# A change to a kernel

A Trainium2 kernel in raw Bass. Each change is traced through the code before it is run; then its result is given, and at the end why.

## The inputs

From the reference program:

~~~python
D_MODEL = 1024
BATCH = 1
SEQ = 512
DEPTH = 1
ATTN_WIDTH = D_MODEL // 2
ATTN_HEAD_DIM = 64
ATTN_QK_DIM = ATTN_HEAD_DIM // 2
ATTN_HEADS = ATTN_WIDTH // ATTN_HEAD_DIM
POOL_WIDTH = D_MODEL // 4
POOL_WINDOWS = (2, 4, 8, 16)
POOL_GROUPS = len(POOL_WINDOWS)
POOL_GROUP_DIM = POOL_WIDTH // POOL_GROUPS
CONV_WIDTH = D_MODEL // 4
CONV_GROUPS = 4
CONV_K = 3
MIX_WIDTH = ATTN_WIDTH + POOL_WIDTH + CONV_WIDTH
IN_WIDTH = 3 * ATTN_WIDTH + POOL_WIDTH + 3 * CONV_WIDTH
D_FF = ((8 * D_MODEL // 3 + 255) // 256) * 256
Q_BLOCK = 128
EPS = 1e-6
HEAD_DIM = 64
NA_HEADS = 8
NB_HEADS = 8
NB_KV_HEADS = 2
GRID_W = 64
NA_KH_MAX = 8
NA_KW = 16
WIN = 128
BLOCK = 128
ROPE_THETA = 10000.0
D_FF_2 = 2816
WIDTH_A = NA_HEADS * HEAD_DIM
WIDTH_BQ = NB_HEADS * HEAD_DIM
WIDTH_BKV = NB_KV_HEADS * HEAD_DIM
D_IN = 3 * WIDTH_A + WIDTH_BQ + 2 * WIDTH_BKV + 2 * D_MODEL
_drawn_inputs = setup_inputs
def setup_inputs(seed=0):
    out = dict(first_inputs(seed))
    for name, value in second_inputs(seed + 1).items():
        if name != "x":
            out[name + "_2"] = value
    return out
def setup_inputs(seed=0):
    import zlib
    import numpy as np
    out = dict(_drawn_inputs(seed))
    spreads = {}
    factors = {'lambda_q1': 8.0,
     'lambda_k1': 8.0,
     'lambda_q2': 5.505,
     'lambda_k2': 8.0,
     'ffn1_norm_2': 6.576,
     'mix_norm_2': 8.0,
     'na_rpb_2': 8.0,
     'sink_logit_2': 8.0,
     'ffn2_norm_2': 19.583,
     'final_norm_2': 7.539}
    for name, (base, spread) in spreads.items():
        noise = np.random.default_rng([zlib.crc32(name.encode()), seed]).standard_normal(out[name].shape)
        drawn = base * np.exp(spread * noise) if base else spread * noise
        out[name] = __import__('jax').numpy.asarray(drawn.astype(out[name].dtype))
    for name, factor in factors.items():
        out[name] = (out[name] * factor).astype(out[name].dtype)
    return out
~~~

## The kernel

This version passes the check below. Parts that the changes do not touch are left out, as marked.

~~~python
from contextlib import ExitStack, contextmanager
import concourse.bass as bass
import numpy as np
from concourse import mybir
P = 128
T = 512
D = 1024
KD = D // P
TT = T // P
FF = 2816
KF = FF // P
HALF = KF // 2
H = 8
DQ1 = 32
DH = 64
# ... lines 16 to 23 left out
KIND = [0, 1, 1, 2]
# ... lines 25 to 37 left out
ROW_OF, _at = {}, 0
for _name, _rows in VECTORS:
    ROW_OF[_name] = _at
# ... lines 41 to 44 left out
def constants():
# ... lines 46 to 60 left out
    half = DH // 2
# ... lines 62 to 79 left out
def repeat(eng, times, slopes):
    before = [(c, c.n, s) for c, s in slopes]
    with eng.Fori(0, times) as i:
        for c, _, s in before:
            c.i, c.slope = i, s
        yield i
    for c, n, s in before:
        assert c.n - n == s, (c.n - n, s)
        c.n, c.i = n + s * times, None
def program(nc, ins, out):
    ctx = ExitStack()
    with ctx:
        def sem(name):
            return ctx.enter_context(nc.semaphore(name))
        BASE = 16512
        LINE, PAGE = 64, 2048
        END = nc.sbuf_usable_end
        area = {"at": BASE}
        def place(name, shape, dt=F32, at=None):
            size = int(np.prod(shape[1:])) * BYTES
            size += -size % LINE
            where = area["at"] if at is None else at
            if at is None:
                area["at"] += size
                assert area["at"] <= END, (name, area["at"], END)
            return nc.alloc_sbuf_tensor_at(name, list(shape), dt, offset=where)
# ... lines 106 to 113 left out
        ident = place("ident", [P, P])
        turn_m = place("turn_m", [P, P])
        rows = place("rows", [P, P])
        vcol = place("vcol", [P, P])
# ... lines 118 to 123 left out
        rcol = place("rcol", [P, 16])
# ... lines 125 to 129 left out
        rsub = place("rsub", [P, 32])
        ms2 = place("ms2", [P, 4])
        area["at"] += -area["at"] % PAGE
# ... lines 133 to 138 stand in the diff
        w_hi = place("w_hi", [P, 2, HALF * P], F32R)
        w_lo = place("w_lo", [P, 2, HALF * P], F32R)
        sub8 = place("sub8", [P, 4])
        lamrow = place("lamrow", [P, 200])
        area["at"] += -area["at"] % PAGE
        acc = place("acc", [P, 2, T])
        sq = place("sq", [P, 2, 2, T])
        rs = place("rs", [P, T])
        rs_half = place("rs_half", [P, T])
        rs_fin = place("rs_fin", [P, T])
        OVER = area["at"]
        BIG_SIZE = 2 * KF * T * BYTES
        BIG = END - BIG_SIZE
        BIG -= BIG % PAGE
        BIG_END = BIG + BIG_SIZE
        eps = small[:, 0:1]
        mean_d = small[:, 1:2]
# ... lines 156 to 160 left out
        (hid_hi, hid_lo), _ = region(BIG, BIG_END, [("hid_hi", [P, KF, T], F32R), ("hid_lo", [P, KF, T], F32R)])
        (t_gate, t_silu, t_hid), _ = region(OVER, BIG, [(n, [P, T], F32) for n in ("t_gate", "t_silu", "t_hid")])
# ... lines 163 to 193 left out
        ya_lo = place("ya_lo", [P, 4, T], F32R, BIG2 + size4)
        m_hi = place("m_hi", [P, KD, T], F32R, BIG2 + 2 * size4)
        yb_hi = place("yb_hi", [P, 4, T], F32R, BIG2 + 4 * size4)
# ... lines 197 to 203 stand in the diff
        near_rows = nc.dram_tensor("near_rows", (P, H * DR * SPAN), F32, kind="Internal").ap()
        v_rows = nc.dram_tensor("v_rows", (T, T), F32, kind="Internal").ap()
        S_V, S_Q0, S_MIX1 = 0, 4, 6
        S_SIDE, S_OUT1 = 20, 28
        S_GU = [36, 96, 206]
        S_DN = [80, 140, 250]
# ... lines 210 to 237 left out
        filled = [sem(f"bank_filled{b}") for b in range(8)]
        emptied = [sem(f"bank_emptied{b}") for b in range(8)]
# ... lines 240 to 248 left out
        squared, summed = sem("squared"), sem("summed")
        cols_set, scale_set, root2 = sem("cols_set"), sem("scale_set"), sem("root2")
# ... lines 251 to 253 left out
        x_new = sem("x_new")
# ... lines 255 to 258 left out
        o_final, tok_set = sem("o_final"), [sem("tok_set0"), sem("tok_set1")]
        scored2, summed2, branch_set, t_set = sem("scored2"), sem("summed2"), sem("branch_set"), sem("t_set")
        dve_step, pool_step = sem("dve_step"), sem("pool_step")
        SQUARES = {"out1": 0, "down0": 8, "down1": 24, "out2": 32, "down2": 40}
        NEW_X = {"out1": 0, "down0": 8, "down1": 16, "out2": 24, "down2": 32}
        SUM0 = 2
        GEN = {"proj1": 0, "y": 1, "ffn0": 2, "ffn1": 3, "mix2": 4, "ffn2": 5}
        bank, before, full, free_at = {}, {}, {}, {}
        last_turn, n_full, n_free = {}, [0] * 8, [0] * 8
        def plan(name, b, complete=None, read=None):
            if complete is None:
                n_full[b] += 1
                complete = (filled[b], n_full[b])
            if read is None:
                n_free[b] += 1
                read = (emptied[b], n_free[b])
            bank[name], before[name], full[name], free_at[name] = b, last_turn.get(b), complete, read
            last_turn[b] = name
        def plan_slab(name, b, s, read=None):
# ... lines 278 to 309 left out
        def plan_scale(name, nth, two=False):
            plan(("sum", name), 6)
            if name == "ffn0":
                plan(("scale", name), 7, read=(scaled_x, KD))
            elif two:
                plan(("scale", name), 7)
                plan(("scale2", name), 6, read=(scale_set, nth))
            else:
                plan(("scale", name), 7, read=(scale_set, nth))
        def plan_ffn(f):
            for n in range(KF):
                m, s = KF * f + n + 1, S_GU[f] + 2 * n
                plan_slab(("gate", f, n), 4 if n == 0 else 0, s, (gate_scaled, m - KF) if f else (gate_act, m))
# ... lines 323 to 329 stand in the diff
            plan_slab(("out1", n), 4 + n % 2, S_OUT1 + n, (x_new, NEW_X["out1"] + n + 1))
        plan_scale("ffn0", 0)
        plan_ffn(0)
        plan_scale("ffn1", 1, two=True)
# ... lines 334 to 339 left out
        plan("kb_turn", 6)
# ... lines 341 to 346 left out
        for u in range(UN2):
            for j in range(2):
                plan(("s2", u, j), 2 * (u % 2) + j)
                plan(("t2", u, j), 4 + j)
        for g in range(UN2 // 4):
            plan(("o2", g), 6)
        for s_ in range(S_MIX2 + 1, S_MERGE):
            plan_slab(("slab", s_), 7, s_)
        for n in range(KD):
            plan_slab(("gb", n), 0, S_MERGE + 2 * n, (sb_set, n + 1))
            plan(("a", n), 1, read=(branch_set, 2 * n + 1))
            plan_slab(("b", n), 2, S_MERGE + 2 * n + 1, (branch_set, 2 * n + 2))
        for n in range(KD):
# ... lines 360 to 370 stand in the diff
        def slot_of(n, i=None, step=1):
            return bass.ds(n if i is None else i * step + n, 1)
        N_CONSTS = 16
# ... lines 374 to 394 left out
        def wait_filled(eng, name, n=None, i=None, step=1):
            key = name if n is None else (*name, n)
            s_, v = full[key]
            if i is not None:
                v = along(lambda m: full[(*name, m)][1], n, i, step)
            eng.wait_ge(s_, v)
            return bank[key]
        def wait_emptied(eng, name):
            eng.wait_ge(*free_at[name])
# ... lines 404 to 415 left out
        def _(pe):
            def bank_of(name):
                return bank[name]
            def take(name, n=None, i=None, step=1):
                key = name if n is None else (*name, n)
                if i is not None:
                    key = (*name, n)
                    assert before[key] == (*name, n - step)
                    pe.wait_ge(free_at[key][0], along(lambda m: free_at[(*name, m)][1], n - step, i, step))
                elif before[key] is not None:
                    pe.wait_ge(*free_at[before[key]])
                return bank[key]
# ... lines 428 to 433 left out
            def await_slab(s, i=None, step=1):
                pe.wait_ge(w_ready, s + 1 if i is None else i * step + s + 1)
            def chunk(o, s, js, xs, ready=None, start=True, stop=True):
                last = None
                for n, (j, (b_hi, b_lo)) in enumerate(zip(js, xs)):
                    if ready is not None:
                        pe.wait_ge(ready[0], ready[1] + n + 1)
                    w = tile(s, j)
                    last = three(o, *w, b_hi, b_lo, start and n == 0, stop and n == len(js) - 1)
                return last
# ... lines 444 to 542 left out
            for t in range(UN1 + 1):
# ... lines 544 to 581 left out
                if u >= 0 and u % 2:
# ... lines 583 to 597 left out
                    last.then_inc(filled[b], 1)
# ... lines 599 to 604 left out
            sub_sums(3).then_inc(filled[b], 1)
            side_chunk(5)
            pe.wait_ge(sub_scaled, 1)
            for c in range(4):
# ... lines 609 to 614 left out
                last.then_inc(filled[b], 1)
                if c < 2:
                    side_chunk(6 + c)
            for n in range(KD):
                await_slab(S_OUT1 + n)
                b = take(("out1", n))
                chunk(psum[:, b, :], S_OUT1 + n, range(4), hs[0:4], (h_ready, 8 * GEN["y"] + 4)).then_inc(w_used, 1)
            def out_proj(key, s0, xs, js, ready):
                def two(n0, i=None):
                    for n in (n0, n0 + 1):
                        await_slab(s0 + n, i, 2)
                        b = take((key,), n, i, 2)
                        chunk(psum[:, b, :], s0 + n, js, xs, ready).then_inc(w_used, 1)
# ... lines 628 to 633 left out
            def token_sums(name, phase, kinds=1):
                pe.wait_ge(summed, SUM0 + SQUARES[phase] + KD * kinds)
                b = take(("sum", name))
                for m in range(kinds):
                    for i in range(TT):
                        last = pe.matmul(psum[:, b, 4 * m + i:4 * m + i + 1], acc[:, m, P * i:P * i + P], mean_d,
                                         start=True, stop=True)
                last.then_inc(filled[b], 1)
            def spread(key, col, ready):
                pe.wait_ge(cols_set, ready)
# ... lines 644 to 647 left out
                last.then_inc(filled[b], 1)
            pe.wait_ge(*free_at[("sub", 3)])
            b = take(("sum", "ffn0"))
            for part_, ready in ((acc[:, 0, :], (summed, SUM0 + KD - 1)), (sq[:, 1, 0, :], (squared, KD))):
# ... lines 652 to 654 left out
                for i in range(TT):
                    last = pe.matmul(psum[:, b, i:i + 1], part_[:, P * i:P * i + P], mean_d,
                                     start=ready[0] is summed and i == 0, stop=ready[0] is squared, skip_group_check=True)
            last.then_inc(filled[b], 1)
            warm(6)
            spread(("scale", "ffn0"), 4, 1)
            warm(20)
            def ffn(f, sums, spreads):
                s0 = S_GU[f]
                h0 = 8 * GEN[f"ffn{f}"]
                def pair(n, i=None):
                    for key, sl in (("gate", 0), ("up", 1)):
                        await_slab(s0 + 2 * n + sl, i, 2)
                        b = take((key, f), n, i)
# ... lines 669 to 676 stand in the diff
                            b = take(("down", f), n, i, 2) if half == 0 else bank_of(("down", f, n))
                            ks = range(HALF * half, HALF * half + HALF)
                            chunk(psum[:, b, :], s, range(HALF), [(hid_hi[:, k, :], hid_lo[:, k, :]) for k in ks],
                                  (hid_ready, KF * f + HALF * half), half == 0, half == 1).then_inc(w_used, 1)
                def first_pair():
                    for n, key in enumerate(("gate", "up")):
                        await_slab(s0 + n)
                        take((key, 0, 0))
                    for k, n in sorted(((k, n) for k in range(KD) for n in range(2)), key=lambda p: p[0] + 2.5 * p[1]):
                        key = ("gate", "up")[n]
                        pe.wait_ge(h_ready, h0 + k + 1)
                        last = three(psum[:, bank_of((key, 0, 0)), :], *tile(s0 + n, k), *hs[k], k == 0, k == KD - 1)
# ... lines 689 to 694 left out
                pair(1)
                with repeat(pe, KF - 2, []) as i:
                    pair(2, i)
# ... lines 698 to 705 stand in the diff
                spread(("scale2", "ffn1"), 4, 3)
            ffn(1, lambda: token_sums("ffn1", "down0", 2), spreads_ffn1)
            for s in range(S_PROJ2, S_PROJ2 + 4):
                await_slab(s)
                for i in range(TT):
                    b = take(("va", i)) if s == S_PROJ2 else i
                    for j in range(2):
                        k = 2 * (s - S_PROJ2) + j
                        pe.wait_ge(h_ready, 8 * GEN["mix2"] + k + 1)
                        ts = slice(P * i, P * i + P)
                        ws = slice(T * j, T * j + T)
# ... lines 717 to 724 left out
            await_slab(s)
# ... lines 726 to 732 left out
            def rope_turn(name, src, n):
# ... lines 734 to 736 left out
                pe.matmul(psum[:, b, :], turn_m[:, :], src, start=True, stop=True).then_inc(filled[b], 1)
# ... lines 738 to 744 left out
            def weigh_values(g):
# ... lines 746 to 762 left out
                last.then_inc(filled[b], 1)
            for t in range(UN2 + 2):
                if t < UN2:
# ... lines 766 to 774 left out
                    for j in range(2):
# ... lines 776 to 783 left out
                        pe.matmul(psum[:, b, 0:width2(t)], q_, k_, start=True, stop=True).then_inc(filled[b], 1)
# ... lines 785 to 795 left out
                if 0 <= u < UN2:
                    for j in range(2):
# ... lines 798 to 802 left out
                        last.then_inc(filled[b], 1)
            wait_emptied(pe, ("o2", UN2 // 4 - 1))
            ab = [(ya_hi[:, k, :], ya_lo[:, k, :]) for k in range(4)], [(yb_hi[:, k, :], yb_lo[:, k, :]) for k in range(4)]
            def gates(n, i=None):
                await_slab(S_MERGE + 2 * n, i, 2)
                b = take(("gb",), n, i)
                chunk(psum[:, b, :], S_MERGE, range(KD), hs).then_inc(w_used, 1)
                await_slab(S_MERGE + 2 * n + 1, i, 2)
                b = take(("a",), n, i)
                chunk(psum[:, b, :], S_MERGE + 1, range(0, 4), ab[0]).then_inc(filled[b], 1)
                b = take(("b",), n, i)
                chunk(psum[:, b, :], S_MERGE + 1, range(4, 8), ab[1]).then_inc(w_used, 1)
            gates(0)
            with repeat(pe, KD - 1, []) as i:
# ... lines 817 to 832 stand in the diff
                sp.dma_start(x_tok[:, i, :], ins["x"][0, P * i:P * i + P, :]).then_inc(x_landed, 16)
            def ada_half(h):
                for k in range(KD):
                    dst, src = (v.rearrange("p (m d) -> p m d", m=2)[:, :, T * h:T * h + T]
                                for v in (ada_w[:, k, :], ins["w_ada"][0, P * k:P * k + P, 0:2 * D]))
# ... lines 838 to 872 left out
            def ffn(f, w_gate, w_up, w_down):
# ... lines 874 to 878 left out
                down = w_down.rearrange("(k p) n -> p k n", p=P)
# ... lines 880 to 928 left out
        def _(act):
# ... lines 930 to 991 left out
            def exps(t, j):
# ... lines 993 to 995 left out
                for m in range(2):
                    at = 2 * j + m
                    act.activation(p1[:, t % 2, j, m, :], p1[:, t % 2, j, m, :], ACT.Exp,
                                   bias=quad[:, t % 2, 4 + at:5 + at], scale=-(2.0 ** -(2 * c + j + 1)),
# ... lines 1000 to 1070 left out
            for c in range(4):
                split_high(S_SIDE + 6 + c)
                act.wait_ge(y_set, c + 1)
                act.activation(h_hi[:, c, :], k1[:, c, :], ACT.Identity).then_inc(h_high, 1)
            def wait_summed(phase, n, i, kinds=1):
                v = SUM0 + SQUARES[phase] + kinds * (n - 1)
                act.wait_ge(summed, v if i is None else i * 2 * kinds + v)
            def square(n, i, m=0, scale=1.0):
                act.activation(sq[:, n % 2, m, :], x[:, slot_of(n, i, 2), :], ACT.Square, scale=scale).then_inc(squared, 1)
            def col_of(name, n, i, step):
                return vcol[:, slot_of(ROW_OF[name] + n, i, step)]
            def wait_new(phase, n, i, step):
                v = NEW_X[phase] + n + 1
                act.wait_ge(x_new, v if i is None else i * step + v)
# ... lines 1085 to 1093 left out
            def out_chunks(phase, s0, col):
                def pair(n0, i=None):
                    for n in (n0, n0 + 1):
                        wait_summed(phase, n, i)
                        split_high(s0 + n + 1, i, 2)
                        wait_new(phase, n, i, 2)
# ... lines 1100 to 1104 left out
            def root(name):
                b = wait_filled(act, ("sum", name))
                act.activation(rcol[:, 0:4], psum[:, b, 0:4], ACT.Sqrt, bias=eps).then_inc(emptied[b], 1)
# ... lines 1108 to 1114 left out
            def ffn(f, between, down, last=False):
                s0 = S_GU[f]
                def pair(n, i=None):
# ... lines 1118 to 1125 left out
                    else:
                        v = KF * (f - 1) + n + 1
                        act.wait_ge(gate_scaled, v if i is None else i + v)
                        act.activation(t_silu[:, :], t_gate[:, :], ACT.Silu).then_inc(gate_act, 1)
# ... lines 1130 to 1133 left out
                    act.activation(hid_hi[:, slot_of(n, i), :], t_hid[:, :], ACT.Identity).then_inc(hid_high, 1)
                pair(0)
                with repeat(act, KF - 2, []) as i:
                    pair(1, i)
                pair(KF - 1)
                def down_pair(n0, i=None):
                    for n in (n0, n0 + 1):
                        s = S_DN[f] + 2 * n
                        wait_summed(f"down{f}", n, i, 2 if f == 0 else 1)
# ... lines 1143 to 1152 stand in the diff
                square(n, i)
                square(n, i, 1, col_of("g_final", n, i, 2))
            ffn(0, lambda: None, down0)
            def scale_ffn1():
                b = wait_filled(act, ("sum", "ffn1"))
                act.activation(ms2[:, :], psum[:, b, 4:8], ACT.Identity)
                root("ffn1")
                act.wait_ge(root2, 1)
                act.activation(rcol[:, 0:4], rcol[:, 12:16], ACT.Sqrt, bias=eps).then_inc(root2, 1)
# ... lines 1162 to 1170 left out
            act.wait_ge(cols_set, 4)
            for i in range(TT):
                b = wait_filled(act, ("va", i))
                act.activation(va[:, i, :], psum[:, b, :], ACT.Identity, scale=rcol[:, 4 + i:5 + i]).then_inc(emptied[b], 1)
# ... lines 1175 to 1178 left out
            last.then_inc(emptied[b], 1)
            for s in range(S_QB, S_QB + 5):
                split_high(s)
            for t in range(UN2 + 3):
                if t < UN2:
# ... lines 1184 to 1187 left out
                    for j in range(2):
                        if not windowed:
                            wait_emptied(act, ("s2", t, j))
                        act.activation(p2[:, t % 2, j, 0:w], p2[:, t % 2, j, 0:w], ACT.Exp, bias=st[:, j:j + 1],
                                       scale=-1.0, accum_out=st[:, 2 + j:3 + j]).then_inc(expd2, 1)
# ... lines 1193 to 1195 left out
                if 0 <= u < UN2:
                    for j in range(2):
# ... lines 1198 to 1202 left out
                        last.then_inc(emptied[b], 1)
# ... lines 1204 to 1212 left out
            def gates(n, i=None):
# ... lines 1214 to 1220 left out
                act.activation(m_hi[:, slot_of(n, i), :], t_m[:, :], ACT.Identity).then_inc(m_high, 1)
            split_high(S_MERGE + 1)
            with repeat(act, KD - 1, []) as i:
# ... lines 1224 to 1226 left out
            def down2(n, i):
                wait_new("down2", n, i, 2)
                square(n, i)
# ... lines 1230 to 1241 stand in the diff
            def done(ins_):
                ins_.then_inc(dve_step, 1)
                steps.n += 1
                dve.wait_ge(dve_step, steps.now())
            for at, value in ((cact_wide[:, :, :], 0.0), (eps, EPS), (mean_d, 1.0 / D), (one_col, 1.0), (small[0:DH, 12:13], 1.0 / DH),
# ... lines 1247 to 1250 left out
            for k in range(KD):
                if k == 4:
                    b = wait_filled(dve, "vectors")
                    dve.tensor_copy(vcol[:, 0:N_ROWS], psum[:, b, 0:N_ROWS]).then_inc(emptied[b], 1)
                b = wait_filled(dve, ("x", k))
                dve.tensor_copy(x[:, k, :], psum[:, b, :]).then_inc(emptied[b], 1)
            wait_emptied(dve, "vectors")
            dve.wait_ge(x_root, 1)
            dve.reciprocal(rcol[:, 8:12], rcol[:, 4:8]).then_inc(x_normed, 1)
            def mod_group(j, n):
                b = wait_filled(dve, ("mod", j))
                dve.tensor_tensor(modc[:, KD * j:KD * j + n], psum[:, b, 0:n], vcol[:, KD * j:KD * j + n], ALU.add)\
                   .then_inc(emptied[b], 1)
                wait_emptied(dve, ("mod", j))
            def mod_scale(dst, at, g):
                dve.scalar_tensor_tensor(out=dst[:, :], in0=modc[:, at:at + KD], scalar=1.0,
                                         in1=vcol[:, ROW_OF[g]:ROW_OF[g] + KD], op0=ALU.add, op1=ALU.mult).then_inc(mod_set, 1)
            def mod_step(r):
# ... lines 1269 to 1275 left out
                else:
                    dve.wait_ge(mod_added, r)
                    dve.scalar_tensor_tensor(out=mod_acc, in0=row, scalar=cact[:, k:k + 1], in1=mod_acc, op0=ALU.mult,
                                             op1=ALU.add).then_inc(mod_added, 1)
# ... lines 1280 to 1284 left out
            def first_half(h):
                b = wait_filled(dve, ("rows", h))
                dve.tensor_copy(mod_rows[:, 2 * P * h:2 * P * h + 2 * P], psum[:, b, 0:2 * P]).then_inc(emptied[b], 1)
# ... lines 1288 to 1290 left out
                dve.tensor_tensor(modc[:, SC1 + 4 * h:SC1 + 4 * h + 4], psum[:, b, 4:8],
                                  vcol[:, SC1 + 4 * h:SC1 + 4 * h + 4], ALU.add).then_inc(emptied[b], 1)
                wait_emptied(dve, ("mod0", h))
                g = ROW_OF["g_mix"] + 4 * h
                dve.scalar_tensor_tensor(out=scale1[:, 4 * h:4 * h + 4], in0=modc[:, SC1 + 4 * h:SC1 + 4 * h + 4],
                                         scalar=1.0, in1=vcol[:, g:g + 4], op0=ALU.add, op1=ALU.mult).then_inc(mod_set, 1)
# ... lines 1297 to 1470 left out
            def token_scale(name):
                wait_emptied(dve, ("sum", name))
                dve.reciprocal(rcol[:, 4:8], rcol[:, 0:4]).then_inc(cols_set, 1)
            def take_scale(name, s):
                split_low(s)
                b = wait_filled(dve, ("scale", name))
                dve.tensor_copy(rs[:, :], psum[:, b, :]).then_inc(scale_set, 1)
                dve.wait_ge(*free_at[("scale", name)])
# ... lines 1479 to 1482 left out
            b = wait_filled(dve, ("scale", "ffn0"))
            for k in range(KD + 1):
# ... lines 1485 to 1489 left out
                if k:
# ... lines 1491 to 1493 left out
                    dve.scalar_tensor_tensor(out=h_lo[:, j, :], in0=x_scaled[:, j % 4, :],
                                             scalar=modc[:, SH2 + j:SH2 + j + 1], in1=h_hi[:, j, :].bitcast(F32),
                                             op0=ALU.add, op1=ALU.subtract).then_inc(h_ready, 1)
            def ffn(f, between, before_down, down, last=False):
                s0 = S_GU[f]
                def pair(n, i=None):
# ... lines 1500 to 1503 left out
                    if f:
                        b = wait_filled(dve, ("gate", f), n, i)
                        dve.tensor_tensor(t_gate[:, :], psum[:, b, :], rs[:, :], ALU.mult).then_inc(gate_scaled, 1)
# ... lines 1507 to 1518 left out
                if f == 0:
# ... lines 1520 to 1522 left out
                    with repeat(dve, KF - 2 - KD, []) as i:
                        pair(1 + KD, i)
                else:
                    with repeat(dve, KF - 2, []) as i:
# ... lines 1527 to 1529 left out
                def down_pair(n0, i=None):
                    for n in (n0, n0 + 1):
                        s = S_DN[f] + 2 * n
# ... lines 1533 to 1539 stand in the diff
            def down0(n, i):
                add_gated(("down", 0), "down0", n, i, GT2)
                next_low("down0", GEN["ffn1"], n, i, gff[:, slot_of(n, i, 2)])
            ffn(0, lambda: None, lambda: mod_group(GT2 // KD, KD), down0)
            def scale_ffn1():
                wait_emptied(dve, ("sum", "ffn1"))
                dve.reciprocal(rcol[:, 8:12], rcol[:, 0:4]).then_inc(cols_set, 1)
                dve.wait_ge(cols_set, 2)
                done(dve.tensor_tensor(rcol[:, 12:16], ms2[:, :], rcol[:, 8:12], ALU.mult))
                dve.tensor_tensor(rcol[:, 12:16], rcol[:, 12:16], rcol[:, 8:12], ALU.mult).then_inc(root2, 1)
                dve.wait_ge(root2, 2)
                done(dve.reciprocal(rcol[:, 4:8], rcol[:, 0:4]))
                dve.tensor_tensor(rcol[:, 4:8], rcol[:, 4:8], rcol[:, 8:12], ALU.mult).then_inc(cols_set, 1)
                split_low(S_GU[1] + 2)
                b = wait_filled(dve, ("scale", "ffn1"))
                dve.tensor_copy(rs_fin[:, :], psum[:, b, :]).then_inc(emptied[b], 1)
# ... lines 1556 to 1559 left out
            def add_scaled(name, phase, n, i):
                b = wait_filled(dve, name, n, i, 2)
                at = slot_of(n, i, 2)
                dve.tensor_tensor(t_gate[:, :], psum[:, b, :], rs_half[:, :], ALU.mult).then_inc(t_set, 1)
                v = {"down1": 0, "down2": KD}[phase] + n + 1
                dve.wait_ge(t_set, v if i is None else i * 2 + v)
                dve.tensor_tensor(x[:, at, :], t_gate[:, :], x[:, at, :], ALU.add).then_inc(x_new, 1)
                wait_new(phase, n, i, 2)
# ... lines 1568 to 1580 left out
            def embed(name, dst):
                b = wait_filled(dve, name)
                dve.tensor_tensor(z_t, psum[:, b, :], sin_sb[:, :], ALU.mult).then_inc(emptied[b], 1)
                done(dve.tensor_tensor(z_c, dst, cos_sb[:, :], ALU.mult))
                wait_emptied(dve, name)
                dve.tensor_tensor(dst, z_t, z_c, ALU.add).then_inc(roped, 1)
# ... lines 1587 to 1602 left out
            for t in range(UN2 + 3):
                if t >= 2 and t % 2 == 0 and t <= UN2:
                    j = t // 2 - 1
                    b = wait_filled(dve, ("slab", S_MIX2 + j))
                    if j < 8 and j % 2 == 0:
                        dve.tensor_tensor(in_blocks(qa[:, j // 2, :]), in_rows(psum[:, b, :]), in_rows(rs_q), ALU.mult)                           .then_inc(emptied[b], 1)
# ... lines 1609 to 1614 left out
                if 0 <= u < UN2:
# ... lines 1616 to 1620 left out
                    dve.reciprocal(st[:, 6:8], st[:, 2:4]).then_inc(recip2, 1)
# ... lines 1622 to 1625 left out
                if t < UN2:
# ... lines 1627 to 1630 left out
                    for j in range(2):
# ... lines 1632 to 1634 left out
                        if windowed:
                            off = P * (kts[0] - (i - 1))
                            bias = band[:, off:off + w]
                        else:
                            bias = near[:, c % 2, j, KIND[i], :]
                        dve.tensor_tensor_reduce(p2[:, t % 2, j, 0:w], psum[:, b, 0:w], bias, 1.0, 3e38, ALU.add, ALU.min,
                                                 st[:, j:j + 1]).then_inc(emptied[b], 1)
                    if windowed:
# ... lines 1643 to 1646 left out
                        dve.tensor_tensor(st[:, 8:10], st[:, 0:2], sink[:, c:c + 5:4], ALU.add).then_inc(scored2, 1)
# ... lines 1648 to 1651 left out
                if t == UN2 + 2 or t >= 7 and t % 4 == 3:
# ... lines 1653 to 1655 left out
                    if g < 4:
                        dve.tensor_tensor(yb_lo[:, g, :], psum[:, b, :], yb_hi[:, g, :].bitcast(F32), ALU.subtract)\
                           .then_inc(emptied[b], 1)
                    else:
                        dve.tensor_tensor(in_rows(ya_lo[:, g - 4, :]), in_blocks(psum[:, b, :]),
                                          in_rows(ya_hi[:, g - 4, :].bitcast(F32)), ALU.subtract).then_inc(emptied[b], 1)
            def merge(n, i=None):
# ... lines 1663 to 1672 left out
                dve.tensor_tensor(t_m[:, :], t_sa[:, :], t_sb[:, :], ALU.add).then_inc(merged, 1)
# ... lines 1674 to 1683 left out
            with repeat(dve, KD // 2, []) as i:
                for n in range(2):
# ... lines 1686 to 1688 left out
                    dve.tensor_tensor(x[:, at, :], psum[:, b:b + 1, :], x[:, at, :], ALU.add).then_inc(x_new, 1)
                    wait_new("out2", n, i, 2)
                    next_low("out2", GEN["ffn2"], n, i, col_of("ffn2_norm_2", n, i, 2))
            def scale_ffn2():
# ... lines 1693 to 1704 stand in the diff
            def done(ins_):
                ins_.then_inc(pool_step, 1)
                steps.n += 1
# ... lines 1708 to 1718 left out
            def window_sum(dst, src, reach, lo, hi):
                left, right = (1, 0) if reach == 0 else (reach, reach)
                done(pool.tensor_tensor(dst[:, lo:hi], src[:, lo - left:hi - left], src[:, lo + right:hi + right], ALU.add))
            for c, dst in ((1, pool_t), (0, pool_d)):
# ... lines 1723 to 1728 left out
                    window_sum(sb_, sa_, 4, 8, T + 8)
                for half in range(2):
                    r = slice(DH * half, DH * half + DH)
# ... lines 1732 to 1745 stand in the diff
                            pool.wait_ge(squared, i * 2 * kinds + v)
                            pool.tensor_tensor(acc[:, m, :], acc[:, m, :], sq[:, n, m, :], ALU.add).then_inc(summed, 1)
                            pool.wait_ge(summed, i * 2 * kinds + v + SUM0)
            wait_filled(pool, ("mod", SC2 // KD))
            pool.memset(acc[:, 0, :], 0.0).then_inc(summed, SUM0)
            pool.wait_ge(summed, SUM0)
            for n in range(KD - 1):
                pool.wait_ge(squared, n + 1)
                pool.tensor_tensor(acc[:, 0, :], acc[:, 0, :], sq[:, n % 2, 0, :], ALU.add).then_inc(summed, 1)
                pool.wait_ge(summed, SUM0 + n + 1)
            wait_filled(pool, ("sum", "ffn0"))
# ... lines 1757 to 1772 left out
            pool.wait_ge(x_new, NEW_X["down1"] + KD)
# ... lines 1774 to 1780 left out
            for c in range(4):
# ... lines 1782 to 1795 left out
                if c == 1:
                    for i in range(TT):
                        wait_emptied(pool, ("va", i))
                    pool.dma_start(v_rows.rearrange("(i p) d -> p i d", p=P), va[:, :, :]).then_inc(v_stored, 16)
                    pool.wait_ge(v_stored, 16)
                    pool.wait_ge(w_ready, S_QB + 4)
                    for r in range(ROWS):
# ... lines 1803 to 1809 stand in the diff
    vectors = {name for name, _ in VECTORS}
    arrays = {}
    for name, a in inputs.items():
        a = np.asarray(a)
# ... lines 1814 to 1827 left out
~~~

## The check

Each version is built for the chip and then run in the instruction-level simulator with its race detector on. The run must end, and the outputs must be finite and agree with the reference within bounds. A version can fail by a data race, a semaphore race, a deadlock, NaN or inf, wrong values, a read of memory that it has not written, or a refusal by the build. The simulator fills memory that was never written with NaN and refuses most reads of bytes that still belong to an earlier tile.

## Change 1, to the kernel above

~~~diff
--- before.py
+++ after.py
@@ -133,6 +133,7 @@
         x = place("x_res", [P, KD, T])
         x_tok = place("x_tok", [P, TT, D], at=area["at"])
         o_scaled = place("o_scaled", [P, KD, T], at=area["at"])
+        H_AT = area["at"]
         h_hi = place("h_hi", [P, KD, T], F32R)
         h_lo = place("h_lo", [P, KD, T], F32R)
         w_raw = place("w_raw", [P, 2, HALF * P])
@@ -197,7 +198,7 @@
         va = place("va", [P, TT, T], F32, ZA_AT)
         (m_lo, t_sa, t_sb, t_m), _ = region(NEAR_AT, ZA_AT, [
             ("m_lo", [P, KD, T], F32R), *((n, [P, T], F32) for n in ("t_sa", "t_sb", "t_m"))])
-        o_tok = place("o_tok", [P, TT, D], at=BIG)
+        o_tok = place("o_tok", [P, TT, D], at=H_AT)
         psum = ctx.enter_context(nc.psum_tensor("psum", [P, 8, T], F32))
         n_rpb = ins["rpb"].shape[0]
         rpb_rows = nc.dram_tensor("rpb_rows", (COLS + 1, n_rpb), F32, kind="Internal").ap()
@@ -323,7 +324,7 @@
                 plan_slab(("up", f, n), 5 if n == 0 else 1, s + 1, (hid_set, m))
             if f == 0:
                 plan(("mod", GT2 // KD), 7)
-            for n in range(KD):
+            for n in range(KD if f < 2 else KD - 1):
                 plan_slab(("down", f, n), 2 + n % 2, S_DN[f] + 2 * n + 1,
                           (t_set, KD * (f - 1) + n + 1) if f else (x_new, NEW_X["down0"] + n + 1))
         for n in range(KD):
@@ -360,11 +361,12 @@
             plan_slab(("out2", n), 4 + n % 2, S_OUT2 + n, (x_new, NEW_X["out2"] + n + 1))
         plan_scale("ffn2", 3)
         plan_ffn(2)
-        for i in range(TT):
-            if i == TT - 1:
-                plan(("sum", "last"), 6)
+        for g in range(2):
+            plan(("last", g), 3 - g, read=(t_set, 2 * KD + g))
+            plan(("sum", "last", g), 6)
+        for i, banks in enumerate(((0, 1), (4, 5), (7, 0), (1, 4))):
             for half in range(2):
-                plan(("fin", i, half), 2 * i + half)
+                plan(("fin", i, half), banks[half], read=(tok_set[half], i + 1))
         def along(value, n, i=None, step=1):
             v = value(n)
             return v if i is None else i * (value(n + step) - v) + v
@@ -669,8 +671,8 @@
                         chunk(psum[:, b, :], s0 + sl, range(KD), hs, (h_ready, h0)).then_inc(w_used, 1)
                         if n == 0:
                             (sums, spreads)[sl]()
-                def down_pair(n0, i=None):
-                    for n in (n0, n0 + 1):
+                def down_pair(n0, i=None, only=2):
+                    for n in range(n0, n0 + only):
                         for half in range(2):
                             s = S_DN[f] + 2 * n + half
                             await_slab(s, i, 4)
@@ -698,8 +700,10 @@
                 if f == 0:
                     mod_columns(GT2 // KD)
                 down_pair(0)
-                with repeat(pe, KD // 2 - 1, []) as i:
+                with repeat(pe, KD // 2 - 1 if f < 2 else KD // 2 - 2, []) as i:
                     down_pair(2, i)
+                if f == 2:
+                    down_pair(KD - 2, only=1)
             ffn(0, None, None)
             def spreads_ffn1():
                 spread(("scale", "ffn1"), 8, 2)
@@ -817,16 +821,48 @@
                 gates(1, i)
             out_proj("out2", S_OUT2, [(m_hi[:, k, :], m_lo[:, k, :]) for k in range(KD)], range(KD), (m_ready, 0))
             ffn(2, lambda: token_sums("ffn2", "out2"), lambda: spread(("scale", "ffn2"), 4, 5))
-            for i in range(TT):
-                if i == TT - 1:
-                    token_sums("last", "down2")
-                for half in range(2):
-                    b = take(("fin", i, half))
-                    for k in range(4):
-                        kk = 4 * half + k
-                        pe.wait_ge(o_final, kk + 1)
-                        last = pe.transpose(psum[:, b, P * k:P * k + P], o_scaled[:, kk, P * i:P * i + P], ident[:, :])
+            def last_half(g, half):
+                s, at = S_DN[2] + 2 * (KD - 1) + half, slice(2 * P * g, 2 * P * g + 2 * P)
+                await_slab(s)
+                b = take(("last", g)) if half == 0 else bank_of(("last", g))
+                xs = [(hid_hi[:, k, at], hid_lo[:, k, at]) for k in range(HALF * half, HALF * half + HALF)]
+                last = chunk(psum[:, b, 0:2 * P], s, range(HALF), xs, None, half == 0, half == 1)
+                if half == 1:
                     last.then_inc(filled[b], 1)
+            def last_turn(i, ks):
+                for k in ks:
+                    half = k // 4
+                    b = take(("fin", i, half)) if k % 4 == 0 else bank_of(("fin", i, half))
+                    pe.wait_ge(o_final, k + 1 + (k == KD - 1 and i >= 2))
+                    last = pe.transpose(psum[:, b, P * (k % 4):P * (k % 4) + P], o_scaled[:, k, P * i:P * i + P], ident[:, :])
+                    if k % 4 == 3:
+                        last.then_inc(filled[b], 1)
+            def last_sums(g):
+                b = take(("sum", "last", g))
+                pe.wait_ge(summed, SUM0 + SQUARES["down2"] + KD - 1)
+                for i in (2 * g, 2 * g + 1):
+                    pe.matmul(psum[:, b, i:i + 1], acc[:, 0, P * i:P * i + P], mean_d, start=i == 2 * g, stop=False,
+                              skip_group_check=True)
+                pe.wait_ge(squared, SQUARES["down2"] + KD + g)
+                for i in (2 * g, 2 * g + 1):
+                    last = pe.matmul(psum[:, b, i:i + 1], sq[:, 1, 0, P * i:P * i + P], mean_d, start=False, stop=True,
+                                     skip_group_check=True)
+                last.then_inc(filled[b], 1)
+            last_half(0, 0)
+            last_half(0, 1)
+            last_turn(0, range(KD - 1))
+            last_turn(1, range(KD - 1))
+            last_half(1, 0)
+            last_sums(0)
+            last_turn(0, [KD - 1])
+            last_turn(1, [KD - 1])
+            last_turn(2, range(4))
+            last_half(1, 1)
+            last_turn(2, range(4, KD - 1))
+            last_turn(3, range(KD - 1))
+            last_sums(1)
+            last_turn(2, [KD - 1])
+            last_turn(3, [KD - 1])
         @block.sync
         def _(sp):
             for i in range(TT):
@@ -1143,10 +1179,28 @@
                         split_high(s + 1, i, 4)
                         if not (last and n == KD - 1):
                             split_high(s + 2, i, 4)
-                        down(n, i)
+                            down(n, i)
                 with repeat(act, KD // 2 - 1, []) as i:
                     down_pair(0, i)
                 down_pair(KD - 2)
+                if last:
+                    last_block()
+            def last_block():
+                for g in range(2):
+                    at = slice(2 * P * g, 2 * P * g + 2 * P)
+                    act.wait_ge(x_new, NEW_X["down2"] + KD + g)
+                    act.activation(sq[:, 1, 0, at], x[:, KD - 1, at], ACT.Square).then_inc(squared, 1)
+                    c = ROW_OF["final_norm_2"] + KD - 1
+                    act.activation(o_scaled[:, KD - 1, at], x[:, KD - 1, at], ACT.Identity, scale=vcol[:, c:c + 1])\
+                       .then_inc(o_final, 1)
+                    b = wait_filled(act, ("sum", "last", g))
+                    act.activation(rcol[:, 2 * g:2 * g + 2], psum[:, b, 2 * g:2 * g + 2], ACT.Sqrt, bias=eps)\
+                       .then_inc(emptied[b], 1)
+                    act.wait_ge(cols_set, 6 + g)
+                    for i in (2 * g, 2 * g + 1):
+                        b = wait_filled(act, ("fin", i, 0))
+                        act.activation(o_tok[:, i, 0:T], psum[:, b, :], ACT.Identity, scale=rcol[:, 4 + i:5 + i])\
+                           .then_inc(tok_set[0], 1)
             def down0(n, i):
                 wait_new("down0", n, i, 2)
                 next_h(n, i, 2, gff[:, slot_of(n, i, 2)])
@@ -1230,12 +1284,6 @@
                 act.activation(o_scaled[:, slot_of(n, i, 2), :], x[:, slot_of(n, i, 2), :], ACT.Identity,
                                scale=col_of("final_norm_2", n, i, 2)).then_inc(o_final, 1)
             ffn(2, lambda: root("ffn2"), down2, last=True)
-            root("last")
-            act.wait_ge(cols_set, 6)
-            for i in range(TT):
-                b = wait_filled(act, ("fin", i, 0))
-                act.activation(o_tok[:, i, 0:T], psum[:, b, :], ACT.Identity, scale=rcol[:, 4 + i:5 + i])\
-                   .then_inc(tok_set[0], 1)
         @block.vector
         def _(dve):
             steps = Count()
@@ -1533,7 +1581,7 @@
                         split_low(s + 1, i, 4)
                         if not (last and n == KD - 1):
                             split_low(s + 2, i, 4)
-                        down(n, i)
+                            down(n, i)
                 with repeat(dve, KD // 2 - 1, [(steps, 2 if f == 1 else 0)]) as i:
                     down_pair(0, i)
                 down_pair(KD - 2)
@@ -1693,12 +1741,19 @@
                 token_scale("ffn2")
                 take_scale("ffn2", S_GU[2] + 2)
             ffn(2, scale_ffn2, lambda: None, lambda n, i: add_scaled(("down", 2), "down2", n, i), last=True)
-            token_scale("last")
-            dve.wait_ge(cols_set, 6)
-            for i in range(TT):
-                b = wait_filled(dve, ("fin", i, 1))
-                dve.tensor_scalar(o_tok[:, i, T:D], psum[:, b, :], rcol[:, 4 + i:5 + i], None, ALU.mult)\
-                   .then_inc(tok_set[1], 1)
+            for g in range(2):
+                at = slice(2 * P * g, 2 * P * g + 2 * P)
+                b = wait_filled(dve, ("last", g))
+                dve.tensor_tensor(t_gate[:, at], psum[:, b, 0:2 * P], rs_half[:, at], ALU.mult).then_inc(t_set, 1)
+                dve.wait_ge(t_set, 2 * KD + g)
+                dve.tensor_tensor(x[:, KD - 1, at], t_gate[:, at], x[:, KD - 1, at], ALU.add).then_inc(x_new, 1)
+                wait_emptied(dve, ("sum", "last", g))
+                dve.reciprocal(rcol[:, 4 + 2 * g:6 + 2 * g], rcol[:, 2 * g:2 * g + 2]).then_inc(cols_set, 1)
+                dve.wait_ge(cols_set, 6 + g)
+                for i in (2 * g, 2 * g + 1):
+                    b = wait_filled(dve, ("fin", i, 1))
+                    dve.tensor_scalar(o_tok[:, i, T:D], psum[:, b, :], rcol[:, 4 + i:5 + i], None, ALU.mult)\
+                       .then_inc(tok_set[1], 1)
         @block.gpsimd
         def _(pool):
             steps = Count()
@@ -1732,14 +1787,14 @@
                     done(pool.tensor_tensor(dst[r, :], pool_s[r, half, 8:8 + T], count_sb[c][r, :], ALU.mult))
                 pool.tensor_tensor(dst[:, :], dst[:, :], pool_u[:, 8:8 + T], ALU.subtract).then_inc(pooled, 1)
                 pool.wait_ge(pooled, 2 - c)
-            def sums(phase, clear, kinds=1):
+            def sums(phase, clear, kinds=1, odd=0):
                 if clear:
                     wait_filled(pool, ("sum", clear))
                     done(pool.memset(acc[:, 0:kinds, :], 0.0))
                 else:
                     pool.memset(acc[:, 0:kinds, :], 0.0).then_inc(summed, 1)
                     pool.wait_ge(summed, SUM0 + SQUARES[phase])
-                with repeat(pool, KD // 2, []) as i:
+                with repeat(pool, KD // 2 - odd, []) as i:
                     for n in range(2):
                         for m in range(kinds):
                             v = SQUARES[phase] + kinds * n + m + 1
@@ -1803,7 +1858,9 @@
                         src = bass.AP(tensor=v_rows.tensor, offset=GRID * r * T, ap=[[T, COLS], [COLS // 2 * T, 7], [1, T]])
                         pool.dma_start(vp[COLS * r:COLS * r + COLS, :, :], src).then_inc(vp_landed, 16)
             sums("out2", "mix2")
-            sums("down2", "ffn2")
+            sums("down2", "ffn2", odd=1)
+            pool.wait_ge(squared, SQUARES["down2"] + KD - 1)
+            pool.tensor_tensor(acc[:, 0, :], acc[:, 0, :], sq[:, 0, 0, :], ALU.add).then_inc(summed, 1)
 def kernel(**inputs):
     from concourse import bacc
     from concourse.bass_utils import run_bass_kernel_spmd
~~~

### Trace

1. The hunks, in order.
- Layout: `H_AT = area["at"]` is recorded before `h_hi`, and `o_tok` moves from `BIG` to `H_AT`.
- `plan_ffn`: in ffn 2, `down` is planned for n = 0..6 only.
- Final plan: `("last", g)` uses banks 3 and 2, `("sum","last",g)` uses bank 6, and `fin` uses bank pairs (0,1), (4,5), (7,0), (1,4), freed by `tok_set`.
- PE: `down_pair` gains `only`. The tail becomes `last_half`, `last_turn` and `last_sums`.
- ACT: `down(n, i)` is skipped for the last n. `last_block` writes sq slot 1, `o_scaled[:, 7]`, rcol and `o_tok[:, i, 0:T]`.
- DVE: the same skip, then a loop over g that writes t_gate, x, rcol and `o_tok[:, i, T:D]`.
- Pool: `odd=1` in the down2 sums, plus one trailing add.

2. PE down trips. The pairs are `down_pair(0)`, then a repeat of KD//2-2 = 2 trips covering n = 2,3 and 4,5, then `only=1` giving n = 6. That is n = 0..6, seven in all. Odd n use bank 3 (last n = 5) and even n use bank 2 (last n = 6). `("last",0)` in bank 3 therefore follows down 5, and `("last",1)` in bank 2 follows down 6. Chaining through `last_turn` is consistent.

3. t_set and x_new. Before the tail, t_set is 8 (down1) + 7 = 15. The tail raises it to 16 and 17. The waits `t_set, 2 * KD + g` are 16 and 17, as are the planned frees. x_new goes from 32+7 = 39 to 40 and 41, and ACT waits for `NEW_X["down2"] + KD + g` = 40 and 41. This closes.

4. Sums. Pool's repeat runs 4-1 = 3 trips (n = 0..5), and the trailing add takes n = 6 from `sq[:, 0, 0, :]`. It waits on squared >= 47, and 6 is even, so the slot is right. summed reaches SUM0+47, which is what `last_sums` awaits. Squares for n = 7 raise squared to 48 and 49, matching `SQUARES["down2"] + KD + g`.
The suspicion is that ACT's write of sq slot 1 meets pool's read for n = 5. Whether a `wait_summed` for n = 7 (SUM0+46, past that read) remains ahead of the skipped `down` on ACT rests on `wait_summed(f"down{f}", n, i, ...)`, which is printed outside the guard, so this closes.

5. Bits in bank 6. In `last_sums(0)` the matmul for i = 0 has start, which clears the bank's has_written bits. i = 1 finds its column's bit clear and overwrites, and the sq matmuls then add. `last_sums(1)` clears the bits again, but only after `take` waits for ACT's `emptied` on g = 0, so columns 0 and 1 have been read. The Trainium skill's page on PSUM says that only bits are cleared, over the whole bank. This closes.

6. o_final. Seven increments come from down2, then 8 and 9 from `last_block`. `k + 1 + (k == KD - 1 and i >= 2)` asks for 8 for blocks 0 and 1, and for 9 for blocks 2 and 3. This matches the two halves of `o_scaled[:, 7, at]`.

7. Is there a cycle among the waits? `last_turn(2, range(4, 7))` takes bank 0 and needs tok_set[0] >= 1. ACT's g = 0 pass needs `("sum","last",0)`, cols_set 6 and `fin(0,0)`, all produced by PE or DVE earlier. `last_turn(3, ...)` takes bank 1 on tok_set[1] >= 1, where DVE's g = 0 pass needs `fin(0,1)`, filled by `last_turn(0, [7])`. Bank 4 for `fin(3,1)` needs tok_set[0] >= 2, which needs `fin(1,0)`, filled early. No cycle appears.

8. Placement of `o_tok`. `place` advances the area only `if at is None`. After `x = place("x_res", ...)`, the lines are:
`x_tok = place("x_tok", [P, TT, D], at=area["at"])`
`o_scaled = place("o_scaled", [P, KD, T], at=area["at"])`
`H_AT = area["at"]`
`h_hi = place("h_hi", [P, KD, T], F32R)`
Neither of the first two advances the area. So H_AT is the offset of `o_scaled` as well as of `h_hi`. With 4-byte elements, `o_scaled` is 8·512·4 = 16384 bytes per partition and `o_tok` is 4·1024·4 = 16384 bytes. They coincide exactly: `o_tok[:, i, 0:T]` is `o_scaled[:, 2i, :]`, and `o_tok[:, i, T:D]` is `o_scaled[:, 2i+1, :]`.

9. Is `h_hi` itself a trouble? Its gate and up reads precede the down matmuls in PE order, and `fin` comes after them. The overlap with `h_hi` closes. The overlap with `o_scaled` is what remains.

10. Who still reads `o_scaled` when `o_tok` is written? ACT at g = 0, i = 0 waits for filled of `("fin",0,0)`, which PE raises at k = 3 of `last_turn(0, range(KD - 1))`. It also waits for cols_set >= 6, which follows `last_sums(0)`. It then writes `o_tok[:, 0, 0:T]`, the bytes of `o_scaled[:, 0, 0:512]`.
After `last_sums(0)`, PE runs `last_turn(0,[7])`, `last_turn(1,[7])`, then `last_turn(2, range(4))`, whose k = 0 transpose reads `o_scaled[:, 0, 256:384]`. Its `take(("fin",2,0))` is bank 7, last used by the ffn2 scale and freed by scale_set. Its other wait is o_final >= 1. Neither mentions tok_set. On the ACT side, no wait covers that transpose. The write and the read are unordered in both directions.

11. DVE likewise. After `fin(0,1)` is filled by `last_turn(0,[7])`, it writes `o_tok[:, 0, T:D]` = `o_scaled[:, 1, :]`. PE reads `o_scaled[:, 1, 256:384]` in `last_turn(2, range(4))` with no wait on tok_set[1]. This is a second unordered pair. A third is ACT's i = 1 write to `o_scaled[:, 2, :]` against `last_turn(3)` at k = 2. tok_set[0] >= 2 is taken only later, at k = 4.

12. Is the damage also certain? `take(("fin",2,1))` waits for tok_set[0] >= 1, so ACT's i = 0 write is complete before `last_turn(3, ...)` starts. At k = 0, that turn reads `o_scaled[:, 0, 384:512]`, now holding token-major output. Output block 3, channels 0..127, is therefore wrong on every schedule. Those values are finite and show only at the final comparison, whereas the race is met while the tail runs.

13. Other places. `hid_hi`/`hid_lo` slices in `last_half` remain intact, because `o_tok` has left BIG. Waits in the output DMA are left out, and the tok_set counts per half still run 1..4.

14. Weighing. The semaphore arithmetic and the bank plan hold. The placement does not: `o_tok` lies on `o_scaled`, whose blocks 2 and 3 are still to be transposed when blocks 0 and 1 are written out. The first fault expected is the unordered ACT or DVE write of `o_tok[:, 0, ...]` against the PE transposes for i = 2, which the race detector should report. Wrong values in block 3 rank behind it, as they are compared only at the end.

Verdict before the run: it fails with a data race (chance of passing: 3 in 100).

### Result

The version failed with a data race.

~~~text
RaceCondition: Single-core race (core 0)
WRITE(o_tok_133) without proper synchronization with prior op READ(o_scaled_69) which is PE instruction #7590, but this WRITE is only synchronized with PE instructions through #7587.
Prior Instruction I-5426 :  PE Matmult wait:S[o_final]>=1 out=[dt.float32@psum_set+3584:[[4096, 128], [1, 128]]] in=[dt.float32@ident_49_set:[[128, 128], [1, 128]], dt.float32@o_scaled_69_set+256:[[4096, 128], [1, 128]]] start_tensor_calc=True stop_tensor_calc=True is_transpose=True tile_size=(128, 128) tile_position=(0, 0) 
Current Instruction I-7505 : ACT Activation wait:S[bank_filled0]>=36 out=[dt.float32@o_tok_133_set:[[4096, 128], [1, 512]]] in=[dt.float32@psum_set:[[4096, 128], [1, 512]], 0, dt.float32@rcol_59_set+4:[[16, 128], [1, 1]], 0] func=ActivationFunctionType.Identity  update:S[tok_set0]++1
~~~

## Trying a fix

Step 10 found it: ACT's write of `o_tok` under bank_filled0>=36 meets PE #7590, the transpose reading `o_scaled` +256, while ordered only through #7587. `o_tok` needs bytes dead throughout the tail; those of `h_lo`, also 16384 per partition, qualify, sparing extra waits.

~~~diff
--- before.py
+++ after.py
@@ -134,6 +134,6 @@
         x_tok = place("x_tok", [P, TT, D], at=area["at"])
         o_scaled = place("o_scaled", [P, KD, T], at=area["at"])
+        h_hi = place("h_hi", [P, KD, T], F32R)
         H_AT = area["at"]
-        h_hi = place("h_hi", [P, KD, T], F32R)
         h_lo = place("h_lo", [P, KD, T], F32R)
         w_raw = place("w_raw", [P, 2, HALF * P])
~~~

`H_AT` now names the start of `h_lo`, so `o_tok` fills exactly its 16384 bytes, beside `o_scaled` and `hid_hi`. The last gate and up matmuls read `h_lo` before the `fin` transposes in PE order, and both writers wait for those. No space or count changes. The risk is a fault in the new tail or a left-out wait that this race hid; the printed bank and semaphore counts close. Chance of passing: 88 in 100.

The patched version passed the check.

The pass confirms that, with `o_tok` on the bytes of `h_lo`, the check finds neither the race nor a fault it hid; the patched version was not run on a chip. That the gate and up matmuls are the last readers of `h_lo`, and that nothing else uses its bytes in the tail, rests partly on left-out lines, among them the one that defines `hs`; for those the passing run is the evidence. It cures the fault: the shared bytes are gone, no wait is added and no part of the change is given up. The same line mends the DVE pair and the third pair, both of step 11. The printed lines show no further place to mend.

## Why change 1 failed

Two names at one offset are one piece of memory, so a write through one needs an order against each read of the same bytes through the other. The rule is the checker's, from the message; the Trainium skill's overview also calls unsynced concurrent access to one memory a real hazard, so the same hazard would stand on a chip (not run). Before the change, `o_tok` lay at `BIG`, clear of `o_scaled`, and was written after the down matmuls had read `hid_hi`.

The trace in hindsight. The trace's forecast was right. Step 8 decided it, by seeing that `place` with `at=` leaves the area unmoved; step 10 then named the exact pair. Step 8 took 4-byte elements, as `BYTES` is not printed; the element counts of the two tensors are equal in any case. Step 13 leaves the output DMA open, its lines being left out; the passing run raises nothing there. The pass of the patched version also supports the closings in steps 2 to 7, within the simulator. Step 12's wrong values in block 3, from `o_scaled[:, 0, 384:512]` read after the overwrite, follow from `take(("fin", 2, 1))` waiting for tok_set[0] >= 1. They were not shown by a run, and the patched version no longer has that overlap.

To carry over. When a buffer is moved, or its writes are made to start earlier, list every tensor whose bytes overlap its range, including those placed with `at=` that do not advance the allocator. For each, check that the last read of the old data on the shared bytes is ordered before the first new write to those bytes.
